# A change to a kernel

A Trainium2 kernel in raw Bass for eight cores. Each change is traced through the code before it is run; then its result is given, and at the end why.

## The inputs

From the reference program:

~~~python
D_MODEL = 1024
BATCH = 2
SEQ = 8192
DEPTH = 4
N_A = DEPTH // 2
N_B = DEPTH - N_A
POOL_WINDOWS = (2, 4, 8, 16)
POOL_GROUPS = len(POOL_WINDOWS)
GC = D_MODEL // POOL_GROUPS
HEAD_DIM = 64
N_HEADS = D_MODEL // HEAD_DIM
N_KV = max(1, N_HEADS // 8)
GROUP = N_HEADS // N_KV
WINDOW = 128
BLK = WINDOW
D_FF = 2816
CONV_W = 3
EPS = 1e-5
kernel_name = "yoco_pool_swa_sink_convffn"
def setup_inputs(seed: int = 0) -> dict:
    key = jax.random.key(seed)
    ks = jax.random.split(key, 20)
    f32 = jnp.float32
    nrm = lambda k, shp, s: jax.random.normal(k, shp, f32) * s
    KVW = 2 * N_KV * HEAD_DIM
    QW = N_HEADS * HEAD_DIM
    return {
        "x": nrm(ks[0], (BATCH, SEQ, D_MODEL), 1.0),
        "norm1_g": 1.0 + nrm(ks[1], (DEPTH, D_MODEL), 0.02),
        "norm2_g": 1.0 + nrm(ks[2], (DEPTH, D_MODEL), 0.02),
        "pool_w": nrm(ks[3], (N_A, POOL_GROUPS, GC, GC), GC ** -0.5),
        "pool_scale": 1.0 + nrm(ks[4], (N_A, D_MODEL), 0.02),
        "kv_norm_g": 1.0 + nrm(ks[5], (D_MODEL,), 0.02),
        "w_kv": nrm(ks[6], (D_MODEL, KVW), D_MODEL ** -0.5),
        "b_kv": nrm(ks[7], (KVW,), 0.02),
        "w_q": nrm(ks[8], (N_B, D_MODEL, QW), D_MODEL ** -0.5),
        "b_q": nrm(ks[9], (N_B, QW), 0.02),
        "sinks": nrm(ks[10], (N_B, N_HEADS), 1.0),
        "w_o": nrm(ks[11], (N_B, QW, D_MODEL), QW ** -0.5),
        "b_o": nrm(ks[12], (N_B, D_MODEL), 0.02),
        "ffn_up": nrm(ks[13], (DEPTH, D_MODEL, 2 * D_FF), D_MODEL ** -0.5),
        "ffn_conv_w": nrm(ks[14], (DEPTH, CONV_W, 2 * D_FF), CONV_W ** -0.5),
        "ffn_conv_b": nrm(ks[15], (DEPTH, 2 * D_FF), 0.02),
        "ffn_down": nrm(ks[16], (DEPTH, D_FF, D_MODEL), D_FF ** -0.5),
        "final_g": 1.0 + nrm(ks[17], (D_MODEL,), 0.02),
    }
~~~

## The kernel

This version passes the check below. Parts that the changes do not touch are left out, as marked.

~~~python
import numpy as np
from contextlib import ExitStack
import concourse.bass as bass
import concourse.mybir as mybir
from concourse.bass_utils import run_bass_kernel_spmd
F32 = mybir.dt.float32
BF16 = mybir.dt.bfloat16
AF = mybir.ActivationFunctionType
ALU = mybir.AluOpType
NCORES = 8
D = 1024
NCH = 8
SEQ = 8192
TOWN = 2048
HX = 168
TT = TOWN + HX
DFF = 2816
NFC = 22
DEPTH = 4
N_A = 2
EPS = 1e-5
KOFF = 132
ALLC = list(range(NCH))
NSLOT = 4
SLOT = 2816
FFN_TILES = [
    [(-150, 584), (584, 1316), (1316, 2048)],
    [(-132, 584), (584, 1316), (1316, 2048)],
    [(-2, 684), (684, 1366), (1366, 2048)],
# ... lines 30 to 38 stand in the diff
    ms = o0 - 2 if m == 0 else o0
    mid = (ms - (16 if m == 0 and l < N_A else 0) + e) // 4 * 2
# ... lines 41 to 80 left out
    col = np.arange(128)[None, :]
# ... lines 82 to 94 left out
        t0 = (core % 4) * TOWN
# ... lines 96 to 114 left out
        masks = np.zeros((128, 5, 128), np.float32)
# ... lines 116 to 124 left out
TILES = [(l, m) for l in range(DEPTH) for m in range(3)]
NT = len(TILES)
# ... lines 127 to 130 left out
        self.pre = pre
        self.f0 = f0
        self.rel = rel
# ... lines 134 to 139 left out
    def next(self, fills=1):
        p = self.k % self.n
        self.k += 1
        u = Use(p, self.rels[p], self.fills[p], self.rels[p] + 1)
        self.fills[p] += fills
        self.rels[p] += 1
        return u
class Tick:
    def __init__(self):
        self.n = 0
    def up(self):
        self.n += 1
        return self.n
def vblk(t):
    return (t + 128) // 128
def att_shape(l, m):
    q0, e = ATT_TILES[m]
    ms = FFN_TILES[l][0][0] - 2 if m == 0 else q0
    return q0, e, ms, q0 + 384
def units_of(l, m):
    q0, e, ms, mid = att_shape(l, m)
    return (["halo"] if m == 0 else []) + list(range(q0, e, 128))
# ... lines 162 to 175 stand in the diff
    us = units_of(l, m)
    q0, e, ms, mid = att_shape(l, m)
    ua = [u for u in us if u == "halo" or u < mid]
# ... lines 179 to 185 stand in the diff
        o = []
        if i >= begin:
            k = -(-len(todo) // (n + 4 - i))
# ... lines 189 to 202 stand in the diff
def weights_of(stage):
    kind, a, b = stage
# ... lines 205 to 216 stand in the diff
    tail = 1.2
# ... lines 218 to 230 left out
def build_program():
# ... lines 232 to 248 left out
    with ExitStack() as st:
        def sb(name, shape, dt):
            return st.enter_context(nc.sbuf_tensor(name, shape, dt))
        x_sb = sb("x_sb", [128, NCH, TT], F32)
        h = sb("h", [128, NCH, HW], BF16)
        G = sb("G", [128, NFC, WMAX], BF16)
        KT = sb("KT", [128, 2, TOWN + KOFF], BF16)
        V = sb("V", [128, 21 * 128], BF16)
# ... lines 257 to 264 stand in the diff
        carry1 = sb("carry1", [128, NCH, 16], BF16)
        carry2 = sb("carry2", [128, NCH, 2], BF16)
# ... lines 267 to 271 left out
        nmax = sb("nmax", [128, 2, 8], F32)
        den = sb("den", [128, 2, 8], F32)
# ... lines 274 to 276 left out
        masks = sb("masks_sb", [128, 5, 128], BF16)
        ones = sb("ones_sb", [128, 128], BF16)
        PS = st.enter_context(nc.psum_tensor("ps", [128, 4096], F32))
        hz = U[:, 0:NCH * (16 + hn1w)].rearrange("p (c t) -> p c t", c=NCH)
        hn1 = hz[:, :, 16:16 + hn1w]
        PO = NCH * (16 + hn1w)
# ... lines 283 to 290 stand in the diff
            return U[:, LO + i * SQN:LO + (i + 1) * SQN]
        def ft_sq(i):
            return FTh[:, i * 2 * FW:(i + 1) * 2 * FW]
        ebuf = [FTh[:, i * 1088:(i + 1) * 1088].rearrange("p (h k) -> p h k", h=8) for i in range(2)]
        ebuf.append(U[:, LO + 1600:LO + 2688].rearrange("p (h k) -> p h k", h=8))
# ... lines 296 to 304 stand in the diff
            return FT[:, (i % 5) * FW:(i % 5) * FW + FW]
        def vcol(name, i):
            o = vl[name] + i
            return vecs[:, o:o + 1]
        def pair(u, lo, hi, p0=0, p1=128):
            return PS[p0:p1, u.p * 1024 + lo:u.p * 1024 + hi]
        def bank(u, lo, hi):
            return PS[:, 3072 + u.p * 512 + lo:3072 + u.p * 512 + hi]
        def sem(name):
            return st.enter_context(nc.semaphore(name))
        full = [sem(f"pair_full{i}") for i in range(3)]
        free = [sem(f"pair_free{i}") for i in range(3)]
        dfull = [sem(f"bank_full{i}") for i in range(2)]
        dfree = [sem(f"bank_free{i}") for i in range(2)]
        wfull = [sem(f"w_loaded{i}") for i in range(NSLOT)]
        sfull = [sem(f"sw_loaded{i}") for i in range(2)]
# ... lines 321 to 327 left out
        ev = sem("up_copied")
        sil = sem("silu_made")
        sq = sem("squares_made")
        lnr = sem("ln_made")
        rr = sem("root_made")
# ... lines 333 to 344 stand in the diff
        mkd = sem("own_masked")
        ydn = sem("y_made")
        sqa = sem("squares_added")
        sqs = sem("squares_summed")
        mul = sem("gated")
# ... lines 350 to 352 left out
        def early_geo(t):
            l, m = TILES[t]
            if l < N_A:
                o0, e, ms, mid = tile_of(l, m)
                a = ms if m > 0 else ms - 16
                base = ms - 16
# ... lines 359 to 373 stand in the diff
# ... lines 374 to 387 left out
        def over(buf, nq, x):
            return flat(buf, nq)[:, x, :].rearrange("p (c q) -> p c q", c=4)
# ... lines 390 to 393 left out
        def _(e):
            P, B = Ring(3), Ring(2)
            wi, si, rt = Tick(), Tick(), Tick()
            def stats_part(dst, u, sem_full, v, n, i):
# ... lines 398 to 404 stand in the diff
                e.wait_ge(sqs, nss.up())
                e.matmul(dst, lhsT=ones[:], rhs=ssum[:, 0:n], start=True, stop=True).then_inc(sem_full[u.p], 1)
            def first_norm():
                base, a, mid, en = early_geo(0)
# ... lines 409 to 431 left out
            def half_stats(u, sqb, i, n):
                e.wait_ge(sq, nsq.up())
                stats_part(pair(u, 0, n), u, full, sqb, n, i)
            def pool(t):
# ... lines 436 to 460 left out
                e.wait_ge(free[uB.p], uB.pre)
# ... lines 462 to 464 left out
                half_stats(uB, ft_sq(3), 1, nB)
# ... lines 466 to 494 stand in the diff
                    u = P.next()
# ... lines 496 to 502 stand in the diff
                l, m = TILES[t]
# ... lines 504 to 517 stand in the diff
                        for hf, (o, n, col) in enumerate(((0, nA, 512 - nA), (nA, nB, 512))):
# ... lines 519 to 525 stand in the diff
                        c0, nq, ks, vb, vd = unit_parts(l, m, tr_u[1])
                        u = P.next()
                        e.wait_ge(free[u.p], u.pre)
                        nun.n += 1
                        e.wait_ge(nrm, nun.n)
# ... lines 531 to 567 left out
                    for dc in os_:
                        if dc == 0:
                            un = made[(1, mid - 128)]
                            e.wait_ge(dfree[un.p], un.rel)
# ... lines 572 to 574 left out
# ... lines 575 to 601 stand in the diff
            def o_group(s0, hf, dc, ms, mid, en):
                a, b = (ms, mid) if hf == 0 else (mid, en)
                s = s0[2 + dc // 4]
                wv = sw[s % 2][:].rearrange("p (k c) -> p k c", k=8)
                dl = dc % 4
                if hf == 0 and dl == 0:
                    e.wait_ge(sfull[s % 2], 16 * (s // 2 + 1))
                u = P.next()
                e.wait_ge(free[u.p], u.pre)
                for c in range(8):
                    z = e.matmul(pair(u, 0, b - a), lhsT=wv[:, c, dl * 128:(dl + 1) * 128], rhs=h[:, c, a - ms:b - ms], start=c == 0, stop=c == 7)
                z.then_inc(full[u.p], 1)
# ... lines 614 to 627 left out
            def up(t, side):
                l, m = TILES[t]
                o0, en, ms, mid = tile_of(l, m)
                base = o0 - 2
                nA, nB = mid - base, en - mid
                off = 512 - nA
                for j in range(NFC):
                    w = wi.up() - 1
                    uw = wr[w % NSLOT][:, 0:2048].rearrange("p (k g c) -> p k g c", k=8, g=2)
                    e.wait_ge(wfull[w % NSLOT], 16 * (w // NSLOT + 1))
                    for gv in range(2):
                        u = P.next()
                        e.wait_ge(free[u.p], u.pre)
                        for hf, (a, n, col) in enumerate(((0, nA, off), (nA, nB, 512))):
                            for k in range(8):
# ... lines 643 to 649 stand in the diff
                        next(side, None)
            def down_group(dw, a, b, o0):
                n = b - a
                u = B.next()
                e.wait_ge(dfree[u.p], u.pre)
# ... lines 655 to 744 left out
        def _(e):
            P, B = Ring(3), Ring(2)
            nln, nun, nzr, nsa, ngx = Tick(), Tick(), Tick(), Tick(), Tick()
            def squares(buf, cs, t0, n):
                e.activation(out=buf[:, 0:4 * n].rearrange("p (c t) -> p c t", c=4), in_=x_sb[:, cs:cs + 4, t0 + HX:t0 + HX + n],
                             func=AF.Square).then_inc(sq, 1)
            def root(ps):
                e.activation(out=ps, in_=ps, func=AF.Ln, bias=epsc[:, 0:1]).then_inc(lnr, 1)
                e.wait_ge(lnr, nln.up())
                e.activation(out=ps, in_=ps, func=AF.Exp, scale=-0.5).then_inc(rr, 1)
# ... lines 755 to 796 left out
            def pool(t):
# ... lines 798 to 818 left out
                e.wait_ge(full[uA.p], uA.f0 + 2)
                root(pair(uA, 0, nA))
                e.wait_ge(full[uB.p], uB.f0 + 2)
                root(pair(uB, 0, nB))
# ... lines 823 to 856 stand in the diff
                j = l - N_A
# ... lines 858 to 860 left out
# ... lines 861 to 869 stand in the diff
                    if tr_u is not None:
                        c0, nq, ks, vb, vd = unit_parts(l, m, tr_u[1])
                        u = P.next()
                        if nun.n > 0:
                            e.wait_ge(mkp, nun.n)
# ... lines 875 to 888 left out
                    if sc_u is not None:
                        c0, nq, ks, vb, vd = unit_parts(l, m, sc_u[1])
                        if n_ == 0:
                            e.wait_ge(mul, NFC * t)
                        for ab in range(2):
                            u = P.next()
                            e.wait_ge(ngm, ngx.up())
# ... lines 896 to 904 stand in the diff
                for _ in range(2):
# ... lines 906 to 936 stand in the diff
# ... lines 937 to 939 left out
                e.wait_ge(mul, NFC * (10 + i + 1))
# ... lines 941 to 1025 left out
                assert next(side, "end") == "end"
# ... lines 1027 to 1033 stand in the diff
            def early(t, joint):
                l, m = TILES[t]
                base, a, mid, en = early_geo(t)
                dst = hn1 if l < N_A else hna
# ... lines 1038 to 1047 left out
                for u, t0, n, r in ((uA, a, nA, bank(uA, 512 - nA, 512)), (uB, mid, nB, bank(uB, 0, nB))):
# ... lines 1049 to 1055 stand in the diff
                        k += 1
                        if joint and k not in (1, 4, 7, 10, 13, 16):
                            yield
                e.wait_ge(n1s, n1.n)
                e.wait_ge(dfree[uB.p], uB.rel)
                if l < N_A and m < 2:
                    e.tensor_copy(carry1[:], hn1[:, :, T - 16:T]).then_inc(car, 1)
                    cr.up()
                if l < N_A and m == 0:
                    o0, _, ms, _ = tile_of(l, m)
# ... lines 1066 to 1088 stand in the diff
                l, m = TILES[t]
                o0, en, ms, mid = tile_of(l, m)
                W = en - ms
                T = 16 + W
# ... lines 1093 to 1098 stand in the diff
                    win = 2 ** (c // 2 + 1)
# ... lines 1100 to 1131 left out
                for g in range(4):
# ... lines 1133 to 1139 left out
                    update(2 * g + 1, us[g][1])
# ... lines 1141 to 1165 stand in the diff
                for ts, b0 in v_allocs(i):
                    nb = len(ts)
                    u = P.next()
                    e.wait_ge(full[u.p], u.f0 + 1)
# ... lines 1170 to 1173 left out
            def attn(t):
# ... lines 1175 to 1179 left out
                def o_update(hf, dc, u):
                    a, b = (ms, mid) if hf == 0 else (mid, en)
                    xa = x_sb[:, dc, a + HX:b + HX]
                    e.wait_ge(full[u.p], u.f0 + 1)
# ... lines 1184 to 1192 stand in the diff
                    su = [P.next(), P.next()] if sc_u is not None else []
# ... lines 1194 to 1217 left out
                    if before is not None:
                        u, k, nq = before
# ... lines 1220 to 1237 stand in the diff
                    if m == 0 and os_ and os_[-1] == 7:
                        ap = x_sb[:, :, ms + HX:HX]
# ... lines 1240 to 1267 stand in the diff
                for c in ALLC:
                    xa = x_sb[:, c, t0 + HX:t0 + HX + n]
                    e.scalar_tensor_tensor(xa, xa, vcol("fing", c), pair(u, 0, n), ALU.mult, ALU.mult).then_inc(ydn, 1)
# ... lines 1271 to 1287 left out
            def up(t, side):
                l, m = TILES[t]
                o0, en, ms, mid = tile_of(l, m)
                W = en - o0
                nA = mid - o0 + 2
                off = 512 - nA
                cwb = l * 132
                for j in range(NFC):
                    for gv in range(2):
                        i = (NFC * t + j) * 2 + gv
                        fc = gv * NFC + j
                        u = P.next()
                        A = F_of(i)[:, 0:W]
                        e.wait_ge(ev, i + 1)
                        e.scalar_tensor_tensor(A, pair(u, off + 1, off + 1 + W), vcol("cw", cwb + 44 + fc), A, ALU.mult, ALU.add).then_inc(cv1, 1)
                        e.wait_ge(cv1, i + 1)
                        e.scalar_tensor_tensor(A, pair(u, off, off + W), vcol("cw", cwb + fc), A, ALU.mult, ALU.add).then_inc(free[u.p], 1)
                    for _ in range(early_steps(t, j)):
                        next(side, None)
# ... lines 1307 to 1374 left out
# ... lines 1375 to 1381 stand in the diff
                for dc in range(NCH if t < NT - 1 else NSLOT):
                    wplan.append((dr["w_down"][l, dc], 2816))
            splan.append((dr["w_pool"][0], 2048))
# ... lines 1385 to 1390 stand in the diff
                    elif kind == "attn":
# ... lines 1392 to 1400 left out
            def load_s(u=None):
# ... lines 1402 to 1405 left out
                ap, n = splan[i]
# ... lines 1407 to 1414 stand in the diff
                acc = sacc[:, :, 0:n]
                if nss.n > 0:
                    e.wait_ge(sqs, nss.n)
# ... lines 1418 to 1442 left out
            def pool(t):
# ... lines 1444 to 1455 left out
# ... lines 1456 to 1466 stand in the diff
# ... lines 1467 to 1469 left out
            def attn(t):
                l, m = TILES[t]
# ... lines 1472 to 1487 stand in the diff
                                                masks[:, 1, :].unsqueeze(1).to_broadcast([128, 8, 128]), ALU.mult)
                        else:
# ... lines 1490 to 1496 stand in the diff
                        k, nq = fresh
                        e.wait_ge(rcp, nrc.up())
                        p = ebuf[k % 3][0:nq, :, 0:128]
                        e.tensor_tensor(p, p, rden[0:nq, k % 2, :].unsqueeze(2).to_broadcast([nq, 8, 128]), ALU.mult).then_inc(nrm, 1)
# ... lines 1501 to 1511 left out
# ... lines 1512 to 1518 stand in the diff
                P.next()
                yield
                P.next()
# ... lines 1522 to 1530 stand in the diff
# ... lines 1531 to 1556 left out
            for t in range(NT):
# ... lines 1558 to 1561 left out
                for j in range(NFC):
# ... lines 1563 to 1565 left out
                    e.wait_ge(sil, NFC * t + j + 1)
                    e.wait_ge(free[u.p], u.rel)
                    e.tensor_tensor(G[:, j, 0:W], F_of(i)[:, 0:W], F_of(i + 1)[:, 0:W], ALU.mult).then_inc(mul, 1)
# ... lines 1569 to 1574 stand in the diff
# ... lines 1575 to 1636 left out
        t0 = (core % 4) * TOWN
        out[b, t0:t0 + TOWN, :] = np.asarray(res.results[core]["yT"]).T
    return out
~~~

## The check

Each version is built for the chip and then run in the instruction-level simulator with its race detector on. The run must end, and the outputs must be finite and agree with the reference within bounds. A version can fail by a data race, a semaphore race, a deadlock, NaN or inf, wrong values, a read of memory that it has not written, or a refusal by the build. The simulator fills memory that was never written with NaN and refuses most reads of bytes that still belong to an earlier tile.

## Change 1, to the kernel above

~~~diff
--- before.py
+++ after.py
@@ -30,9 +30,10 @@
     [(0, 684), (684, 1366), (1366, 2048)],
 ]
 ATT_TILES = [(0, 768), (768, 1408), (1408, 2048)]
-KV_RANGES = [(-132, 512), (512, 1280), (1280, 2048)]
+KV_RANGES = [(-132, 768), (768, 1408), (1408, 2048)]
 WMAX = 736
 HW = 772
+AW = 900
 FW = 776
 def tile_of(l, m):
     o0, e = FFN_TILES[l][m]
@@ -162,14 +163,12 @@
 def side_stages(t):
     l, m = TILES[t]
     out = []
-    if l == 1 and m >= 1:
-        out.append(("kv", m - 1, 0))
-    if l == 2 and m == 0:
-        out.append(("kv", 2, 0))
     if l == 3 and m >= 1:
         out.append(("final", m - 1, 0))
     if t + 1 < NT:
         nl, nm = TILES[t + 1]
+        if nl == N_A:
+            out.append(("kv", nm, 0))
         out.append(("pool" if nl < N_A else "attn", nl, nm))
     return out
 def unit_steps(l, m):
@@ -179,7 +178,7 @@
     ub = [u for u in us if u not in ua]
     seq = [(g, u) for part in (ua, ub) for g in range(2) for u in part]
     n = len(seq)
-    steps = [(None, None, None, c, []) for c in range(5)]
+    steps = [(None, None, None, [c], []) for c in range(4)]
     begin = 2 * len(ua) + 4
     todo = list(range(8))
     for i in range(n + 4):
@@ -189,14 +188,14 @@
             o = [todo.pop(0) for _ in range(k)]
         def at(k):
             return seq[k] if 0 <= k < n else None
-        steps.append((at(i), at(i - 3), at(i - 4), 5 + i if i < 3 else None, o))
+        steps.append((at(i), at(i - 3), at(i - 4), ([4], [5], [6, 7])[i] if i < 3 else [], o))
     return steps
 def steps_of(stage):
     kind, a, b = stage
     if kind == "pool":
         return 13
     if kind == "kv":
-        return 7
+        return 2
     if kind == "final":
         return 5
     return len(unit_steps(a, b)) + 7
@@ -205,12 +204,12 @@
     if kind == "pool":
         return [0.0, 0.5, 0.5, 1.0, 1.0, 1.0, 1.0, 1.0, 1.0, 0.5, 1.3, 1.3, 1.4]
     if kind == "kv":
-        return [0.0, 1.0, 1.0, 1.0, 1.0, 0.0, 0.0]
+        return [0.0, 0.0]
     if kind == "final":
         return [0.0, 1.0, 1.0, 0.5, 0.5]
     out = []
-    for sc_u, tr_u, pr_u, qc, os_ in unit_steps(a, b):
-        out.append((0.0 if sc_u is None else 0.7) if qc is not None else 0.6 if os_ else 1.0)
+    for sc_u, tr_u, pr_u, qcs, os_ in unit_steps(a, b):
+        out.append((0.0 if sc_u is None else 0.7) if qcs else 0.6 if os_ else 1.0)
     return out + [0.3, 0.3, 0.4, 0.6, 0.8, 0.9, 1.0]
 def plan_of(t):
     ws = [w for s in side_stages(t) for w in weights_of(s)]
@@ -257,8 +256,8 @@
         wr = [sb(f"wr{i}", [128, SLOT], BF16) for i in range(NSLOT)]
         sw = [sb(f"sw{i}", [128, 4096], BF16) for i in range(2)]
         hn1w = 16 + WMAX
-        SQN = 4 * (HW // 2 + 2)
-        UB = NCH * HW + 2 * SQN
+        SQN = 4 * (AW // 2)
+        UB = NCH * AW + 2 * SQN
         U = sb("U", [128, UB], BF16)
         FT = sb("ft", [128, 5 * FW], F32)
         FTh = FT[:].bitcast(BF16)
@@ -283,8 +282,8 @@
         pfl = U[:, PO:PO + 4 * hn1w].bitcast(F32)
         psum = pfl[:, 0:hn1w]
         w2 = U[:, PO + 2 * hn1w:PO + 4 * hn1w].rearrange("p (c t) -> p c t", c=2)
-        hna = U[:, 0:NCH * HW].rearrange("p (c t) -> p c t", c=NCH)
-        LO = NCH * HW
+        hna = U[:, 0:NCH * AW].rearrange("p (c t) -> p c t", c=NCH)
+        LO = NCH * AW
         def pool_sq(i):
             return U[:, PO + i * 2 * hn1w:PO + (i + 1) * 2 * hn1w]
         def attn_sq(i):
@@ -296,9 +295,9 @@
         ptr = FTh[:, 2176:3200]
         ppr = [FTh[:, 3200 + i * 1024:4224 + i * 1024] for i in range(2)]
         pdi = [FTh[:, 5248 + i * 1024:6272 + i * 1024] for i in range(2)]
-        gfl = G[:, 19:22, :].rearrange("p f t -> p (f t)")
-        sacc = gfl[:, 0:1568].bitcast(F32).rearrange("p (c t) -> p c t", c=2)
-        ssum = gfl[:, 1568:1960]
+        gfl = G[:, 18:22, :].rearrange("p f t -> p (f t)")
+        sacc = gfl[:, 0:1800].bitcast(F32).rearrange("p (c t) -> p c t", c=2)
+        ssum = gfl[:, 1800:2250]
         def ft_sq_att(i):
             return U[:, i * 1552:(i + 1) * 1552]
         def F_of(i):
@@ -333,12 +332,13 @@
         cv1 = sem("conv_tap1")
         n1s = sem("norm1_made")
         hns = sem("norm2_made")
-        kvs = sem("kvnorm_made")
+        wsc = sem("weights_scaled")
         car = sem("carry_moved")
         psm = sem("pool_sum")
         pds = sem("pool_difference")
         mrg = sem("blocks_merged")
         ngm = sem("maximum_made")
+        dsm = sem("denominator_summed")
         rcp = sem("denominator_inverse")
         nrm = sem("probabilities_made")
         mkp = sem("before_masked")
@@ -359,15 +359,16 @@
             else:
                 q0, e, ms, mid = att_shape(l, m)
                 a = base = ms
+                if l == N_A:
+                    a, e = KV_RANGES[m]
+                    base, mid = a, (a + e) // 4 * 2
             return base, a, mid, e
         def norm2_geo(t):
             l, m = TILES[t]
             o0, e, ms, mid = tile_of(l, m)
             return o0 - 2, ms, mid, e
-        def kv_geo(i):
-            a, b = KV_RANGES[i]
-            mid = (a // 128 * 128) + 384 if i else 252
-            return a, a, mid, b
+        def att_col(l, m):
+            return att_shape(l, m)[2] - (KV_RANGES[m][0] if l == N_A else att_shape(l, m)[2])
         def v_allocs(i):
             a, b = KV_RANGES[i]
             ts = list(range(max(a, -128), b, 128))
@@ -398,7 +399,7 @@
                 for c in range(4):
                     o = e.matmul(dst, lhsT=ones[:], rhs=v[:, c * n:(c + 1) * n], start=i == 0 and c == 0, stop=i == 1 and c == 3)
                 o.then_inc(sem_full[u.p], 1)
-            nsq, nun, npr = Tick(), Tick(), Tick()
+            nsq, nun, npr, nws = Tick(), Tick(), Tick(), Tick()
             n1use, n2use = {}, {}
             nss = Tick()
             def sum_stats(dst, u, sem_full, n):
@@ -466,29 +467,18 @@
                 yield
                 yield
             def kv(i):
-                a, _, mid, b = kv_geo(i)
-                nA, nB = mid - a, b - mid
+                a, b = KV_RANGES[i]
+                n1 = n1use[3 * N_A + i]
+                nA = (b - a) // 4 * 2
                 s = si.up() - 1
                 kvw = sw[s % 2][:, 0:2048].rearrange("p (k c) -> p k c", k=8)
-                uA, uB = P.next(2), P.next(2)
-                yield
-                e.wait_ge(free[uA.p], uA.pre)
-                half_stats(uA, ft_sq(0), 0, nA)
-                half_stats(uA, ft_sq(1), 1, nA)
-                yield
-                e.wait_ge(free[uB.p], uB.pre)
-                half_stats(uB, ft_sq(2), 0, nB)
-                half_stats(uB, ft_sq(3), 1, nB)
-                yield
-                yield
-                yield
-                e.wait_ge(sfull[s % 2], 16 * (s // 2 + 1))
+                e.wait_ge(wsc, nws.up())
                 u = P.next()
                 e.wait_ge(free[u.p], u.pre)
-                for hf, (o, n, col) in enumerate(((0, nA, 512 - nA), (nA, nB, 512))):
-                    e.wait_ge(free[(uA, uB)[hf].p], (uA, uB)[hf].rel)
+                for hf, (o, n, col) in enumerate(((0, nA, 512 - nA), (nA, b - a - nA, 512))):
+                    e.wait_ge(dfree[n1[hf].p], n1[hf].rel)
                     for k in range(8):
-                        z = e.matmul(pair(u, col, col + n), lhsT=kvw[:, k, 0:128], rhs=h[:, k, o:o + n], start=k == 0, stop=k == 7)
+                        z = e.matmul(pair(u, col, col + n), lhsT=kvw[:, k, 0:128], rhs=hna[:, k, o:o + n], start=k == 0, stop=k == 7)
                 z.then_inc(full[u.p], 1)
                 yield
                 for ts, b0 in v_allocs(i):
@@ -496,7 +486,7 @@
                     e.wait_ge(free[u.p], u.pre)
                     for q, t0 in enumerate(ts):
                         for k in range(8):
-                            z = e.matmul(pair(u, q * 128, (q + 1) * 128), lhsT=h[:, k, t0 - a:t0 - a + 128], rhs=kvw[:, k, 128:256], start=k == 0, stop=k == 7)
+                            z = e.matmul(pair(u, q * 128, (q + 1) * 128), lhsT=hna[:, k, t0 - a:t0 - a + 128], rhs=kvw[:, k, 128:256], start=k == 0, stop=k == 7)
                     z.then_inc(full[u.p], 1)
                 yield
             def attn(t):
@@ -504,14 +494,17 @@
                 q0, en, ms, mid = att_shape(l, m)
                 nA, nB = mid - ms, en - mid
                 s0 = [si.up() - 1 for _ in range(4)]
+                ac = att_col(l, m)
                 qrel, made = {}, {}
                 nT = nO = 0
-                for sc_u, tr_u, pr_u, qc, os_ in unit_steps(l, m):
-                    if qc is not None:
+                for sc_u, tr_u, pr_u, qcs, os_ in unit_steps(l, m):
+                    for qc in qcs:
                         s = s0[qc // 4]
                         wv = sw[s % 2][:].rearrange("p (k c) -> p k c", k=8)
                         cl = qc % 4
-                        if cl == 0:
+                        if cl == 0 and l == N_A:
+                            e.wait_ge(wsc, nws.up())
+                        elif cl == 0:
                             e.wait_ge(sfull[s % 2], 16 * (s // 2 + 1))
                         u = P.next()
                         e.wait_ge(free[u.p], u.pre)
@@ -519,7 +512,7 @@
                             if qc == 0:
                                 e.wait_ge(dfree[n1use[t][hf].p], n1use[t][hf].rel)
                             for k in range(8):
-                                z = e.matmul(pair(u, col, col + n), lhsT=wv[:, k, cl * 128:(cl + 1) * 128], rhs=hna[:, k, o:o + n], start=k == 0, stop=k == 7)
+                                z = e.matmul(pair(u, col, col + n), lhsT=wv[:, k, cl * 128:(cl + 1) * 128], rhs=hna[:, k, ac + o:ac + o + n], start=k == 0, stop=k == 7)
                         z.then_inc(full[u.p], 1)
                         qrel[qc] = u
                     if tr_u is not None:
@@ -575,27 +568,29 @@
                 e.wait_ge(dfree[lastu.p], lastu.rel)
                 b2, a2, mid2, e2 = norm2_geo(t)
                 n2A, n2B = mid2 - a2, e2 - mid2
-                o_group(s0, 1, 0, ms, mid, en)
-                o_group(s0, 1, 1, ms, mid, en)
-                yield
-                o_group(s0, 1, 2, ms, mid, en)
-                o_group(s0, 1, 3, ms, mid, en)
-                uA = P.next(2)
-                e.wait_ge(free[uA.p], uA.pre)
-                half_stats(uA, ft_sq_att(0), 0, n2A)
-                half_stats(uA, ft_sq_att(1), 1, n2A)
-                yield
-                o_group(s0, 1, 4, ms, mid, en)
-                o_group(s0, 1, 5, ms, mid, en)
-                yield
-                o_group(s0, 1, 6, ms, mid, en)
-                o_group(s0, 1, 7, ms, mid, en)
-                yield
-                uB = P.next(2)
-                e.wait_ge(free[uB.p], uB.pre)
-                half_stats(uB, ft_sq_att(2), 0, n2B)
-                yield
-                half_stats(uB, ft_sq_att(3), 1, n2B)
+                for dc in (0, 1):
+                    o_group(s0, 1, dc, ms, mid, en)
+                yield
+                for dc in (2, 3):
+                    o_group(s0, 1, dc, ms, mid, en)
+                uA = B.next(2)
+                e.wait_ge(dfree[uA.p], uA.pre)
+                for i in range(2):
+                    e.wait_ge(sq, nsq.up())
+                    stats_part(bank(uA, 0, n2A), uA, dfull, ft_sq_att(i), n2A, i)
+                yield
+                for dc in (4, 5):
+                    o_group(s0, 1, dc, ms, mid, en)
+                yield
+                for dc in (6, 7):
+                    o_group(s0, 1, dc, ms, mid, en)
+                yield
+                yield
+                uB = B.next(2)
+                e.wait_ge(dfree[uB.p], uB.pre)
+                for i in range(2):
+                    e.wait_ge(sq, nsq.up())
+                    stats_part(bank(uB, 0, n2B), uB, dfull, ft_sq_att(2 + i), n2B, i)
                 n2use[t] = (uA, uB)
                 yield
                 yield
@@ -643,7 +638,7 @@
                                 if j == 0 and gv == 0 and k < 7:
                                     e.wait_ge(hns, 14 * t + 7 * hf + k + 1)
                                 if j == 0 and gv == 0 and k == 7:
-                                    e.wait_ge(free[n2use[t][hf].p], n2use[t][hf].rel)
+                                    e.wait_ge((free if l < N_A else dfree)[n2use[t][hf].p], n2use[t][hf].rel)
                                 z = e.matmul(pair(u, col, col + n), lhsT=uw[:, k, gv, :], rhs=h[:, k, a:a + n], start=k == 0, stop=k == 7)
                         z.then_inc(full[u.p], 1)
                     for _ in range(early_steps(t, j)):
@@ -823,34 +818,18 @@
                 yield
                 yield
             def kv(i):
-                a, _, mid, b = kv_geo(i)
-                nA, nB = mid - a, b - mid
-                uA, uB = P.next(2), P.next(2)
-                e.wait_ge(mul, NFC * ((4, 5, 6)[i] + 1))
-                squares(ft_sq(0), 0, a, nA)
-                squares(ft_sq(1), 4, a, nA)
-                yield
-                squares(ft_sq(2), 0, mid, nB)
-                squares(ft_sq(3), 4, mid, nB)
-                yield
-                e.wait_ge(full[uA.p], uA.f0 + 2)
-                root(pair(uA, 0, nA))
-                yield
-                e.wait_ge(full[uB.p], uB.f0 + 2)
-                root(pair(uB, 0, nB))
-                yield
-                yield
+                a, b = KV_RANGES[i]
+                nA = (b - a) // 4 * 2
                 u = P.next()
                 e.wait_ge(full[u.p], u.f0 + 1)
                 for g in range(2):
                     for x in range(2):
-                        z = e.activation(out=KT[64 * x:64 * x + 64, g, a + KOFF:b + KOFF], in_=pair(u, 512 - nA, 512 + nB, 64 * g, 64 * g + 64),
+                        z = e.activation(out=KT[64 * x:64 * x + 64, g, a + KOFF:b + KOFF], in_=pair(u, 512 - nA, 512 - nA + b - a, 64 * g, 64 * g + 64),
                                          func=AF.Identity, bias=vecs[64 * g:64 * g + 64, vl["bk"]:vl["bk"] + 1], scale=0.125)
                 z.then_inc(free[u.p], 1)
                 yield
                 for _ in v_allocs(i):
-                    u = P.next()
-                e.wait_ge(full[u.p], u.f0 + 1)
+                    P.next()
                 yield
             def attn(t):
                 l, m = TILES[t]
@@ -861,9 +840,10 @@
                 b2, a2, mid2, e2 = norm2_geo(t)
                 n2A, n2B = mid2 - a2, e2 - mid2
                 upd = []
+                early_sq = False
                 n_ = nT = 0
-                for sc_u, tr_u, pr_u, qc, os_ in unit_steps(l, m):
-                    if qc is not None:
+                for sc_u, tr_u, pr_u, qcs, os_ in unit_steps(l, m):
+                    for qc in qcs:
                         u = P.next()
                         e.wait_ge(full[u.p], u.f0 + 1)
                         e.activation(out=h[:, qc, 0:W], in_=pair(u, 512 - nA, 512 + nB), func=AF.Identity, bias=vcol("bq", j * 8 + qc)).then_inc(free[u.p], 1)
@@ -896,9 +876,13 @@
                             for k in range(4):
                                 i = 4 * ab + k
                                 z = e.activation(out=ebuf[n_ % 3][0:nq, i, 0:129], in_=heads(u, nq)[:, k, 0:129], func=AF.Exp,
-                                                 bias=nmax[0:nq, n_ % 2, i:i + 1], accum_out=den[0:nq, n_ % 2, i:i + 1])
+                                                 bias=nmax[0:nq, n_ % 2, i:i + 1], accum_out=den[0:nq, n_ % 2, i:i + 1] if ab == 0 else None)
                             z.then_inc(free[u.p], 1)
                         n_ += 1
+                    if m > 0 and not early_sq and len(upd) >= 4:
+                        early_sq = True
+                        e.wait_ge(free[upd[3].p], upd[3].rel)
+                        squares(ft_sq_att(0), 0, a2, n2A)
                     for dc in os_:
                         upd.append(P.next())
                     yield
@@ -906,31 +890,32 @@
                     upd.append(P.next())
                 if m == 0:
                     e.wait_ge(zro, nzr.up())
-                e.wait_ge(free[upd[3].p], upd[3].rel)
-                squares(ft_sq_att(0), 0, a2, n2A)
+                if not early_sq:
+                    e.wait_ge(free[upd[3].p], upd[3].rel)
+                    squares(ft_sq_att(0), 0, a2, n2A)
                 e.wait_ge(free[upd[7].p], upd[7].rel)
                 squares(ft_sq_att(1), 4, a2, n2A)
                 yield
                 for _ in range(2):
                     upd.append(P.next())
-                uA = P.next(2)
+                uA = B.next(2)
                 yield
                 for _ in range(2):
                     upd.append(P.next())
-                e.wait_ge(full[uA.p], uA.f0 + 2)
-                root(pair(uA, 0, n2A))
+                e.wait_ge(dfull[uA.p], uA.f0 + 2)
+                root(bank(uA, 0, n2A))
+                e.wait_ge(free[upd[11].p], upd[11].rel)
+                squares(ft_sq_att(2), 0, mid2, n2B)
                 yield
                 for _ in range(2):
                     upd.append(P.next())
-                e.wait_ge(free[upd[11].p], upd[11].rel)
-                squares(ft_sq_att(2), 0, mid2, n2B)
-                yield
-                uB = P.next(2)
+                yield
                 e.wait_ge(free[upd[15].p], upd[15].rel)
                 squares(ft_sq_att(3), 4, mid2, n2B)
                 yield
-                e.wait_ge(full[uB.p], uB.f0 + 2)
-                root(pair(uB, 0, n2B))
+                uB = B.next(2)
+                e.wait_ge(dfull[uB.p], uB.f0 + 2)
+                root(bank(uB, 0, n2B))
                 yield
                 yield
             def final(i):
@@ -1027,7 +1012,7 @@
         @block.vector
         def _(e):
             P, B = Ring(3), Ring(2)
-            nrr, n1, hn, cr, ps_, nrc, nmg = Tick(), Tick(), Tick(), Tick(), Tick(), Tick(), Tick()
+            nrr, n1, hn, cr, ps_, nrc, nmg, ns = Tick(), Tick(), Tick(), Tick(), Tick(), Tick(), Tick(), Tick()
             nd = Tick()
             def apply(dst, t0, n, gname, gi, c, r):
                 return e.scalar_tensor_tensor(dst, x_sb[:, c, t0 + HX:t0 + HX + n], vcol(gname, gi + c), r, ALU.mult, ALU.mult)
@@ -1049,7 +1034,10 @@
                     if u is uA or not joint:
                         e.wait_ge(rr, nrr.up())
                     for c in ALLC:
-                        z = apply(dst[:, c, t0 - base:t0 - base + n], t0, n, "n1g", l * 8, c, r)
+                        if l == N_A:
+                            z = e.tensor_tensor(dst[:, c, t0 - base:t0 - base + n], x_sb[:, c, t0 + HX:t0 + HX + n], r, ALU.mult)
+                        else:
+                            z = apply(dst[:, c, t0 - base:t0 - base + n], t0, n, "n1g", l * 8, c, r)
                         if c < 7:
                             n1.up()
                         z.then_inc(n1s if c < 7 else dfree[u.p], 1)
@@ -1066,23 +1054,24 @@
                     e.tensor_copy(h16[:], hn1[:, :, 16 - ms:32 - ms]).then_inc(car, 1)
                     cr.up()
                 yield
-            def half_norm(t, hf, u):
+            def half_norm(t, hf, u, ps, done, cs=ALLC):
                 l, m = TILES[t]
                 base, a, mid, en = norm2_geo(t)
                 t0, t1 = ((a, mid), (mid, en))[hf]
                 n = t1 - t0
-                if hf == 0 and m > 0:
-                    e.tensor_copy(h[:, :, 0:2], carry2[:]).then_inc(car, 1)
-                    e.wait_ge(car, cr.up())
-                e.wait_ge(rr, nrr.up())
-                for c in ALLC:
-                    z = apply(h[:, c, t0 - base:t0 - base + n], t0, n, "n2g", l * 8, c, pair(u, 0, n))
-                    z.then_inc(hns if c < 7 else free[u.p], 1)
+                if cs[0] == 0:
+                    if hf == 0 and m > 0:
+                        e.tensor_copy(h[:, :, 0:2], carry2[:]).then_inc(car, 1)
+                        e.wait_ge(car, cr.up())
+                    e.wait_ge(rr, nrr.up())
+                for c in cs:
+                    z = apply(h[:, c, t0 - base:t0 - base + n], t0, n, "n2g", l * 8, c, ps)
+                    z.then_inc(hns if c < 7 else done[u.p], 1)
                     if c < 7:
                         hn.up()
-                if hf == 1 and m < 2:
+                if hf == 1 and m < 2 and cs[-1] == 7:
                     e.wait_ge(hns, hn.n)
-                    e.wait_ge(free[u.p], u.rel)
+                    e.wait_ge(done[u.p], u.rel)
                     e.tensor_copy(carry2[:], h[:, :, en - base - 2:en - base]).then_inc(car, 1)
                     e.wait_ge(car, cr.up())
             def pool(t):
@@ -1093,6 +1082,7 @@
                 z0 = 16 - ms
                 nA, nB = mid - ms, en - mid
                 us = []
+                ns.up()
                 def sums(c):
                     src = hn1[:, c, :]
                     io = rl["invcnt"] + c * 16
@@ -1141,25 +1131,12 @@
                     yield
                 uA, uB = P.next(2), P.next(2)
                 yield
-                half_norm(t, 0, uA)
-                yield
-                half_norm(t, 1, uB)
+                half_norm(t, 0, uA, pair(uA, 0, nA), free)
+                yield
+                half_norm(t, 1, uB, pair(uB, 0, nB), free)
                 yield
             def kv(i):
-                a, _, mid, b = kv_geo(i)
-                nA, nB = mid - a, b - mid
-                uA, uB = P.next(2), P.next(2)
-                yield
-                yield
-                e.wait_ge(rr, nrr.up())
-                for c in ALLC:
-                    apply(h[:, c, 0:nA], a, nA, "kvg", 0, c, pair(uA, 0, nA)).then_inc(kvs if c < 7 else free[uA.p], 1)
-                yield
-                e.wait_ge(rr, nrr.up())
-                for c in ALLC:
-                    apply(h[:, c, nA:nA + nB], mid, nB, "kvg", 0, c, pair(uB, 0, nB)).then_inc(kvs if c < 7 else free[uB.p], 1)
-                yield
-                yield
+                ns.up()
                 P.next()
                 yield
                 bvv = reps[:, rl["bv"]:rl["bv"] + 128]
@@ -1184,9 +1161,16 @@
                     e.scalar_tensor_tensor(xa, pair(u, 0, b - a), vcol("bo", j * 8 + dc), xa, ALU.add, ALU.add).then_inc(free[u.p], 1)
                 if t == 6:
                     e.wait_ge(cmask, 16)
-                for sc_u, tr_u, pr_u, qc, os_ in unit_steps(l, m):
-                    if qc is not None:
+                for sc_u, tr_u, pr_u, qcs, os_ in unit_steps(l, m):
+                    for qc in qcs:
                         P.next()
+                        if qc == 3 and l == N_A:
+                            s = ns.n + 1
+                            w = sw[s % 2][:].rearrange("p (k c) -> p k c", k=8)
+                            e.wait_ge(sfull[s % 2], 16 * (s // 2 + 1))
+                            for k in range(8):
+                                z = e.tensor_scalar(w[:, k, :], w[:, k, :], vcol("n1g", 8 * l + k), None, ALU.mult)
+                            z.then_inc(wsc, 1)
                     tu = P.next() if tr_u is not None else None
                     if pr_u is not None:
                         B.next()
@@ -1220,18 +1204,22 @@
                         if nrc.n >= 2:
                             e.wait_ge(nrm, nrc.n - 1)
                         e.wait_ge(free[u.p], u.rel)
+                        e.tensor_reduce(den[0:nq, k, 4:8], ebuf[(n_ - 1 - (sc_u is not None)) % 3][0:nq, 4:8, 0:129], mybir.AxisListType.X, ALU.add).then_inc(dsm, 1)
+                        e.wait_ge(dsm, nrc.n + 1)
                         e.reciprocal(rden[0:nq, k, :], den[0:nq, k, :]).then_inc(rcp, 1)
                         nrc.n += 1
                     if tu is not None:
                         c0, nq, ks, vb, vd = unit_parts(l, m, tr_u[1])
                         e.wait_ge(free[tu.p], tu.rel)
-                        if nq == 128:
-                            z = e.tensor_tensor(ppr[nT % 2].rearrange("p (c q) -> p c q", c=8), ptr.rearrange("p (c q) -> p c q", c=8),
-                                                masks[:, 0, :].unsqueeze(1).to_broadcast([128, 8, 128]), ALU.mult)
-                        else:
-                            for x in range(2):
-                                z = e.tensor_tensor(over(ppr[nT % 2], nq, x), over(ptr, nq, x), masks[:, 0, 0:nq].unsqueeze(1).to_broadcast([128, 4, nq]), ALU.mult)
-                        z.then_inc(mkp, 1)
+                        own = [(pdi, 1, mkd)] if sc_u is None else []
+                        for buf, k, s in [(ppr, 0, mkp)] + own:
+                            if nq == 128:
+                                z = e.tensor_tensor(buf[nT % 2].rearrange("p (c q) -> p c q", c=8), ptr.rearrange("p (c q) -> p c q", c=8),
+                                                    masks[:, k, :].unsqueeze(1).to_broadcast([128, 8, 128]), ALU.mult)
+                            else:
+                                for x in range(2):
+                                    z = e.tensor_tensor(over(buf[nT % 2], nq, x), over(ptr, nq, x), masks[:, k, 0:nq].unsqueeze(1).to_broadcast([128, 4, nq]), ALU.mult)
+                            z.then_inc(s, 1)
                         nT += 1
                     for dc, u in zip(os_, ous):
                         o_update(0, dc, u)
@@ -1240,28 +1228,25 @@
                         e.wait_ge(free[ous[-1].p], ous[-1].rel)
                         e.tensor_scalar(ap, ap, vcol("flag", 0), None, ALU.mult).then_inc(zro, 1)
                     yield
-                ou = [P.next(), P.next()]
-                for k in range(2):
-                    o_update(1, k, ou[k])
-                yield
-                ou = [P.next(), P.next()]
-                uA = P.next(2)
-                for k in range(2):
-                    o_update(1, 2 + k, ou[k])
-                yield
-                ou = [P.next(), P.next()]
-                for k in range(2):
-                    o_update(1, 4 + k, ou[k])
-                half_norm(t, 0, uA)
-                yield
-                ou = [P.next(), P.next()]
-                for k in range(2):
-                    o_update(1, 6 + k, ou[k])
-                yield
-                uB = P.next(2)
-                yield
-                yield
-                half_norm(t, 1, uB)
+                ns.n += 4
+                base, a2, mid2, e2 = norm2_geo(t)
+                for i in range(2):
+                    ou = [P.next(), P.next()]
+                    for k in range(2):
+                        o_update(1, 2 * i + k, ou[k])
+                    if i == 1:
+                        uA = B.next(2)
+                    yield
+                for i in range(2):
+                    ou = [P.next(), P.next()]
+                    for k in range(2):
+                        o_update(1, 4 + 2 * i + k, ou[k])
+                    half_norm(t, 0, uA, bank(uA, 0, mid2 - a2), dfree, ALLC[4 * i:4 * i + 4])
+                    yield
+                yield
+                uB = B.next(2)
+                yield
+                half_norm(t, 1, uB, bank(uB, 0, e2 - mid2), dfree)
                 yield
             def scale_out(t0, n, u):
                 e.wait_ge(rr, nrr.up())
@@ -1375,7 +1360,7 @@
         @block.gpsimd
         def _(e):
             P, B = Ring(3), Ring(2)
-            wplan, splan = [], []
+            wplan, splan, scaled = [], [], []
             for t, (l, m) in enumerate(TILES):
                 for j in range(NFC):
                     wplan.append((dr["w_up"][l, j], 2048))
@@ -1385,6 +1370,7 @@
             for t in range(NT):
                 for kind, a, b in side_stages(t):
                     if kind == "kv":
+                        scaled += [len(splan), len(splan) + 1]
                         splan.append((dr["w_kvl"], 2048))
                     elif kind == "pool":
                         splan.append((dr["w_pool"][a], 2048))
@@ -1407,8 +1393,18 @@
                 if u is not None:
                     e.wait_ge(full[u.p], u.f0 + 1)
                 e.dma_start(out=sw[i % 2][:, 0:n], in_=ap).then_inc(sfull[i % 2], 16)
-            nsq, nad, nss, nrc = Tick(), Tick(), Tick(), Tick()
+            nsq, nad, nss, nrc, nsc = Tick(), Tick(), Tick(), Tick(), Tick()
             held = []
+            def scale_w(k, n, gname, gi):
+                i = nsc.n // 8
+                nsc.up()
+                s = scaled[i]
+                w = sw[s % 2][:, 0:n].rearrange("p (k c) -> p k c", k=8)
+                if k == 0:
+                    e.wait_ge(sfull[s % 2], 16 * (s // 2 + 1))
+                z = e.tensor_scalar(w[:, k, :], w[:, k, :], vcol(gname, gi + k), None, ALU.mult)
+                if k == 7:
+                    z.then_inc(wsc, 1)
             def sum_squares(q0, q1, n, read):
                 v0 = q0[:, 0:4 * n].rearrange("p (c t) -> p c t", c=4)
                 v1 = q1[:, 0:4 * n].rearrange("p (c t) -> p c t", c=4)
@@ -1456,11 +1452,6 @@
                 yield
                 yield
             def kv(i):
-                P.next(2)
-                P.next(2)
-                nsq.n += 4
-                for _ in range(5):
-                    yield
                 P.next()
                 yield
                 for _ in v_allocs(i):
@@ -1472,16 +1463,17 @@
                 held = []
                 n_ = nT = 0
                 fresh = None
-                for sc_u, tr_u, pr_u, qc, os_ in unit_steps(l, m):
+                for sc_u, tr_u, pr_u, qcs, os_ in unit_steps(l, m):
                     if held:
                         load_s(held.pop())
-                    if qc is not None:
+                    for qc in qcs:
                         u = P.next()
                         if qc % 4 == 3:
                             held.append(u)
                     if tr_u is not None:
                         c0, nq, ks, vb, vd = unit_parts(l, m, tr_u[1])
                         u = P.next()
+                    if tr_u is not None and sc_u is not None:
                         e.wait_ge(free[u.p], u.rel)
                         if nq == 128:
                             z = e.tensor_tensor(pdi[nT % 2].rearrange("p (c q) -> p c q", c=8), ptr.rearrange("p (c q) -> p c q", c=8),
@@ -1490,7 +1482,7 @@
                             for x in range(2):
                                 z = e.tensor_tensor(over(pdi[nT % 2], nq, x), over(ptr, nq, x), masks[:, 1, 0:nq].unsqueeze(1).to_broadcast([128, 4, nq]), ALU.mult)
                         z.then_inc(mkd, 1)
-                        nT += 1
+                    nT += tr_u is not None
                     if pr_u is not None:
                         B.next()
                     if fresh is not None:
@@ -1512,7 +1504,7 @@
                 yield
                 P.next()
                 u = P.next()
-                P.next(2)
+                B.next(2)
                 yield
                 load_s(u)
                 P.next()
@@ -1522,9 +1514,9 @@
                 u = P.next()
                 yield
                 load_s(u)
-                P.next(2)
+                yield
+                B.next(2)
                 nsq.n += 4
-                yield
                 yield
                 yield
             def final(i):
@@ -1569,6 +1561,9 @@
                     load_w()
                     for _ in range(early_steps(t, j)):
                         next(ear, None)
+                    if t + 1 < NT and TILES[t + 1][0] == N_A and 8 <= j < 20:
+                        for k in ((2 * j - 16, 2 * j - 15) if j < 12 else (j - 12,)):
+                            scale_w(k, *((2048, "kvg", 0) if j < 12 else (4096, "n1g", 8 * N_A)))
                     if t == 0 and j == 2:
                         e.dma_start(out=masks[:], in_=dr["masks"]).then_inc(cmask, 16)
                     if t == NT - 1 and j in (3, 7, 11, 15):
~~~

### Trace

1. Hunks in order.
 - `KV_RANGES` is regrouped to the attention tiles; `AW = 900` is new.
 - Stages: `kv` joins the side stages of t=5,6,7 and shrinks to 2 steps; q chunks become lists, with `[6, 7]` in one step.
 - Buffers: U grows, `hna`/`LO`/`SQN` are resized, `sacc`/`ssum` now start at G chunk 18.
 - Semaphores: `kvs` goes; `wsc` and `dsm` come.
 - Geometry: `early_geo` for l=2 covers the KV range; `att_col` is added.
 - PE: `kv` reads `hna`; q waits `wsc`; norm2 statistics of attention move from pairs to banks.
 - ACT: `kv` loses its norm, one early square is added, `accum_out` stays only for `ab == 0`.
 - Vector: l=2 norm without gain, split `half_norm`, q1 scaling, `tensor_reduce` into `den`, own mask for the last units.
 - GpSimd: `scale_w`, `scaled`, fewer own masks.

2. Geometry and sizes. m=0: a=-132, e=768, mid=636//4*2=318, so 450 and 450. m=1: 768..1408, mid 1088, 320 and 320. m=2: mid 1728, 320 and 320. `kv` uses `(b - a) // 4 * 2` = 450 or 320, the same split. `hna` is 900 wide; `att_col` is -4+132=128 for m=0, and 128+772=900 fits exactly. `SQN`=1800=4*450. `sacc` 1800 bf16 = 900 fp32 = 2*450; `ssum` is 450. K goes to pair columns 62..512 and 512..962, each within one bank. V blocks run -128..640, and the last read ends at 640+132+128=900. All close.

3. Space, bytes per partition: x 70912, h 12352, G 32384, KT 8720, V 5376, wr 22528, sw 16384, U 10800*2=21600, FT 15520, masks 1280, ones 256, carries 288. The sum is 207600 of about 212992, leaving 5392 for `vecs`, `reps` and small tiles. Those declarations are left out. From the visible indices (4*132 conv columns, norm gains, biases, `invcnt` 128, `bv` 128) roughly 4 to 5 KB is likely. This stays tight and cannot be closed exactly.

4. Is x still the layer-1 output when `kv` normalises it? kv(0) needs x up to 768 during up(5); tile (1,1) finished at 1316. kv(1) needs 768..1408 during up(6); attention (2,0) touched only below 768. kv(2) needs 1408 and up; attention (2,1) ended at 1408. Tile m's keys start at q0-128 or -132, which are stored already. Closed.

5. Gain folding. `hna` holds x*r. KV weights get `kvg`, q weights `n1g` at row 16; both scale the contraction rows, k being the chunk. Slots: pools take plan entries 0..5, kv 6, q 7 and 8, o 9 and 10, next kv 11. Vector's `ns.n` is 6 after the pools and 7 after kv, so `s = ns.n + 1` = 8 is q1; `ns.n += 4` gives 11. `scaled` is [6,7,11,12,...]. `scale_w`: j=8..11 gives k=0..7 for kv, j=12..19 gives k=0..7 for q0; `nsc.n // 8` advances correctly. Both engines accept SBUF bf16 with a [P,1] scalar.

6. `wsc` has two incrementing engines. Per tile: kv 1, q0 2 (GpSimd), q1 3 (Vector). Can q1's increment meet PE's wait for 2? Vector first waits q1's `sfull`. Entry 8 shares slot 0 with kv, so its load must follow the V matmuls; GpSimd reaches that in its side `kv`, after the up loop where q0's scaling sits. Vector also waits for V results. The next kv increment comes in the following up, after PE waited for 3. No mix-up is visible. The exact line of that load is left out.

7. `mkd` also gains a second engine: Vector for i=n..n+2, GpSimd before. Could Vector's increment for unit n-3 come before GpSimd's for n-4? Vector waits `free[tu.p]`, given by ACT after filling the single `ptr`. ACT must not overwrite `ptr` before its readers end; the printed `e.wait_ge(mkp, nun.n)` guards one reader, and the guard for the other lies in lines 875 onward, left out. With that guard the order holds. `pdi` reuse follows PE's transposes, issued after the older product. No printed line contradicts this.

8. Ring agreement in the attention tail. PE: uA in segment 2, uB in segment 6, seven yields. ACT: uA segment 2, uB segment 6, seven. Vector: uA at i=1 (segment 2), a bare yield as 5, uB 6, norm 7. GpSimd: `B.next(2)` segments 2 and 6. `kv` has two segments on PE and ACT, as `steps_of` states. All agree.

9. Deadlock over two banks? uA is held from segment 2 to Vector's segment 4, while down groups also take B. Two down groups between would stop PE on uA's bank before it issues o groups 6 and 7, which Vector needs first. Weights between them are 0.4+0.6=1.0. For l=2, m=1 the total is 2.1+7+2.4+4.3, plus 1.2 if `tail` is added, about 17 over sixteen groups (eight chunks by two halves): about 0.94 group per unit. So at most one group falls between, on the other bank. Segments 6 to 7 give about the same. m=0 has more weight, so fewer groups. The planner's body is left out; the numbers favour no cycle.

10. `den`. The index `(n_ - 1 - (sc_u is not None)) % 3` picks the previous step's unit if `n_` is raised in the score part before it. Vector waits `free[u.p]` after ACT's last exp, sums 129 columns including the sink, waits `dsm`, inverts, and only then `rcp` lets GpSimd scale `ebuf`. The explicit wait is what the Trainium skill's VectorE page asks for in a same-engine read after write. ACT's next use of that `ebuf`, three units on, waits for a later Vector maximum. Closed.

11. Early square for m>0: channels 0..3 need `upd[3]`, which is waited. Columns 684..1024 lie below att mid 1152, and 1366..1706 below 1792. The target U[0:1552] is `hna`, last read by q matmuls well before. m=0 still waits `zro`. `half_norm` 0 writes h columns up to 344, while PE's second half reads from 384 up. Closed.

12. G chunk 18 as scratch: written by GpSimd's gate at j=18. The early sums must end before; `early_steps` is left out, but `scale_w` starting at j=8 suggests they end well earlier. PE's `ssum` read precedes its j=20 matmuls if so, and those gate the G[20] write. The previous down reads precede up(t) on PE.

13. Weighing: no certain fault appears. The riskiest new access is the bank-held uA beside down groups; the weights leaving at most one group between segments 2 and 4 answer it, as far as printed. Residual doubts are the space total and the planner. The forecast is a pass.

Verdict before the run: it passes the check (chance of passing: 72 in 100).

### Result

The version failed with a semaphore race.

~~~text
SemaphoreRace: DVE (I-24137) increments semaphore 146:weights_scaled from 2 to 3 and is not ordered after PE (I-7237)'s wait for it >= 2, which can be met by Pool (I-28044) (incremented it to 2) and also by this update: on hardware the wait may pass after either.
~~~

## Trying a fix

DVE's update 2 to 3 of weights_scaled is Vector's `z.then_inc(wsc, 1)` after q chunk 3, for q1. Pool's update to 2 ends `scale_w` for q0, and PE's wait >= 2 is `e.wait_ge(wsc, nws.up())` at `qc == 0`. Vector waits for q1's `sfull`. That load likely follows the V matmuls, but PE waits only for count 1 before them. A later DMA issue on Pool is no wait for q0's scaling to complete. The detector finds Vector's update unordered after PE's wait, and reports either update as able to meet it. The change's shared `wsc` set this off. A repair can let only q0's scaling meet the wait for q0. A semaphore of Vector's own does so at all three layer-2 tiles without a new wait between engines.

~~~diff
--- before.py
+++ after.py
@@ -334,4 +334,5 @@
         hns = sem("norm2_made")
         wsc = sem("weights_scaled")
+        wsv = sem("q1_weights_scaled")
         car = sem("carry_moved")
         psm = sem("pool_sum")
@@ -504,5 +505,5 @@
                         cl = qc % 4
                         if cl == 0 and l == N_A:
-                            e.wait_ge(wsc, nws.up())
+                            e.wait_ge(*((wsc, nws.up()) if qc == 0 else (wsv, m + 1)))
                         elif cl == 0:
                             e.wait_ge(sfull[s % 2], 16 * (s // 2 + 1))
@@ -1171,5 +1172,5 @@
                             for k in range(8):
                                 z = e.tensor_scalar(w[:, k, :], w[:, k, :], vcol("n1g", 8 * l + k), None, ALU.mult)
-                            z.then_inc(wsc, 1)
+                            z.then_inc(wsv, 1)
                     tu = P.next() if tr_u is not None else None
                     if pr_u is not None:
~~~

Pool alone now raises `wsc`, twice per layer-2 tile, and PE takes counts 1 to 6 for kv and q0. Vector alone raises `wsv`, and PE takes `m + 1` for q1. Each later update follows the counted ones on its own engine. One semaphore is added and no SBUF. What remains is a fault hidden behind this one: `mkd` also has two incrementing engines, its guard lies in left-out lines, and the planner's order is unseen. Chance of passing: 77 in 100.

The patched version passed the check.

The run confirms that the patched version passes; it was not run on a chip. Giving Vector `wsv` cures the fault: no count from q1 can meet the wait for q0. It keeps the change and adds no wait, only one semaphore. The order of q1's load, which the cause calls likely, rests on left-out lines. `mkd` still has two producers; no printed line shows a fault there.

## Why change 1 failed

An increment that a wait did not count is safe when it is ordered after that wait, or after the increments that the wait counted. This rule is the detector's. Before the change the q weights were not scaled, and PE waited on `sfull`, which Pool's loads alone raise, one semaphore per slot.

Chip harm is unclear. A value of 3 is harmless if Pool's 2 has always landed first. If not, PE could read q weights not yet fully scaled.

The trace in hindsight. Step 6 went wrong. It asked the right question and closed it with "GpSimd reaches that in its side `kv`, after the up loop where q0's scaling sits". That places the issue of q1's load after the issue of q0's scaling. It does not show that the scaling has completed when the load, and then Vector's scaling, run. An order after that completion would have been enough, and so would one after PE's wait for 2.

Listing Vector's waits before `if qc == 3 and l == N_A` would have shown the gap. `P.next()` waits for nothing, the V results come from matmuls that PE issues before its wait for 2, and `sfull` comes from a DMA into kv's slot. The line that issues that DMA is left out, but a wait for a q0 matmul there would have ordered Vector's increment after PE's wait for 2, and the report denies that order. A `dfull` wait would help if a down group fell before q chunk 3; the steps up to it weigh 0.0, and the planner is left out. "After PE waited for 3" covers only the next tile.

The patched version leaves step 7's `mkd` with two producers, and leaves the bank form that step 9 weighed by an average number of down groups. It passed with both, which bears out the outcome of those steps but does not turn the average into a proof.

To carry over. When a change lets a second engine increment a counted semaphore, look for an edge to the new increment from each earlier wait on it, or from the completion of the increments that the wait counted. The order in which one engine issues a computation and a later load does not supply that edge.
